# A change to a kernel

A Trainium2 kernel in Tile for eight cores. Each change is traced through the code before it is run; then its result is given, and at the end why.

## The inputs

From the reference program:

~~~python
D_MODEL = 1024
BATCH = 1
SEQ = 256
DEPTH = 2
DEC_BATCH = 1
DEC_SEQ = 256
PAST_LEN = 128
GRID_W = 64
HEAD_DIM = 64
A_HEADS = D_MODEL // 256
A_V_DIM = 2 * HEAD_DIM
A_WIDTH = A_HEADS * A_V_DIM
B_HEADS = D_MODEL // 128
B_WIDTH = B_HEADS * HEAD_DIM
AB_IN = 3 * A_WIDTH + 3 * B_WIDTH
C_HEADS = D_MODEL // HEAD_DIM
C_KV_HEADS = C_HEADS // 4
C_GROUP = C_HEADS // C_KV_HEADS
C_IN = (C_HEADS + 2 * C_KV_HEADS) * HEAD_DIM
ROPE_AXIS_DIM = HEAD_DIM // 2
ROPE_THETA = 10000.0
NA_ROWS_MAX = 8
NA_COLS = 16
Q_BLOCK = 128
D_FF = 2816
NORM_EPS = 1e-6
N_EVEN = (DEPTH + 1) // 2
N_ODD = DEPTH // 2
kernel_name = 'hybrid_diff_na_axial_gqa_macaron_encoder'
~~~

The reference program's inputs, by name, type and shape, before any split over the cores:

~~~text
x_prompt: bfloat16 [1, 256, 1024]
x_sample: bfloat16 [1, 256, 1024]
ffn1_norm: bfloat16 [2, 1024]
ffn1_w_gate: bfloat16 [2, 1024, 2816]
ffn1_w_up: bfloat16 [2, 1024, 2816]
ffn1_w_down: bfloat16 [2, 2816, 1024]
mix_norm: bfloat16 [2, 1024]
ab_w_in: bfloat16 [1, 1024, 3072]
ab_w_out: bfloat16 [1, 1024, 1024]
a_q_norm: bfloat16 [1, 64]
a_k_norm: bfloat16 [1, 64]
a_lambda_q1: bfloat16 [1, 64]
a_lambda_k1: bfloat16 [1, 64]
a_lambda_q2: bfloat16 [1, 64]
a_lambda_k2: bfloat16 [1, 64]
a_sub_norm: bfloat16 [1, 128]
b_q_norm: bfloat16 [1, 64]
b_k_norm: bfloat16 [1, 64]
b_rpb: bfloat16 [1, 8, 15, 31]
c_w_in: bfloat16 [1, 1024, 1536]
c_w_out: bfloat16 [1, 1024, 1024]
c_q_norm: bfloat16 [1, 64]
c_k_norm: bfloat16 [1, 64]
ffn2_norm: bfloat16 [2, 1024]
ffn2_w_gate: bfloat16 [2, 1024, 2816]
ffn2_w_up: bfloat16 [2, 1024, 2816]
ffn2_w_down: bfloat16 [2, 2816, 1024]
final_norm: bfloat16 [2, 1024]
~~~

## The kernel

This version passes the check below.

~~~python
import math
from contextlib import ExitStack
import ml_dtypes
import numpy as np
import concourse.bass as bass
from concourse import mybir
BF = mybir.dt.bfloat16
H16 = mybir.dt.float16
F32 = mybir.dt.float32
F32R = mybir.dt.float32r
ALU = mybir.AluOpType
ACTF = mybir.ActivationFunctionType
AX = mybir.AxisListType
ENG = mybir.EngineType
GROUPS = [list(range(8))]
D, T, NK, TOK = 1024, 256, 8, 32
FF = 352
EPS = 1e-6
ALL = ("core_a", "core_b", "hbm")
KT = [(0, 128), (128, 128), (256, 96)]
def input_shard_spec():
    return {
        "ffn1_w_gate": (None, None, ALL),
        "ffn1_w_up": (None, None, ALL),
        "ffn1_w_down": (None, ALL, None),
        "ffn2_w_gate": (None, None, ALL),
        "ffn2_w_up": (None, None, ALL),
        "ffn2_w_down": (None, ALL, None),
        "b_rpb": (None, ALL, None, None),
        "c_w_out": (None, ALL, None),
    }
def _tables():
    ident = np.eye(128, dtype=np.float32)
    ones = np.full((128, 128), 1.0 / D, np.float32)
    blk = np.zeros((128, 128), np.float32)
    blk[:64, :64] = 1.0 / 64
    blk[64:, 64:] = 1.0 / 64
    ones128 = np.full((128, 128), 1.0 / 128, np.float32)
    rot = np.zeros((128, 128), np.float32)
    for m in range(128):
        if m % 32 < 16:
            rot[m + 16, m] = -1.0
        else:
            rot[m - 16, m] = 1.0
    c = np.arange(64)
    start = np.clip(c - 8, 0, 48)
    win = (c[None, :] >= start[:, None]) & (c[None, :] < start[:, None] + 16)
    m01 = np.tile(win.astype(np.float32), (2, 1))
    mneg = np.where(m01 > 0, 0.0, -1e30).astype(np.float32)
    mats = np.concatenate([ones, blk, ones128, rot, m01, mneg], axis=1)
    t = np.arange(T)
    p = np.arange(128)
    d = p % 64
    inv = (10000.0 ** (-np.arange(0, 32, 2, dtype=np.float32) / 32)).astype(np.float32)
    pos = np.where((d // 32 == 0)[:, None], (t // 64)[None, :], (t % 64)[None, :]).astype(np.float32)
    ang = pos * inv[d % 16][:, None]
    cs = np.concatenate([np.cos(ang), np.sin(ang)], axis=1)
    alibi = np.zeros((8, 128, T), np.float32)
    for r in range(8):
        slope = 2.0 ** (-8.0 * (r // 2 + 1) / 4)
        q = (r % 2) * 128 + np.arange(128)
        alibi[r] = -slope * np.abs(q[:, None] - t[None, :])
    bf = ml_dtypes.bfloat16
    ids = np.concatenate([ident.astype(bf).view(np.uint16), ident.astype(np.float16).view(np.uint16)], axis=1).view(bf)
    late = np.concatenate([mats, cs], axis=1).astype(np.float32)
    return ids, late, alibi.astype(bf)
def kernel(tc, ins, outs):
    nc = tc.nc
    ids_np, late_np, alibi_np = _tables()
    ids_d = nc.inline_tensor(ids_np, name="ids")
    late_d = nc.inline_tensor(late_np, name="latec")
    alibi_d = nc.inline_tensor(alibi_np, name="alibi")
    es = ExitStack()
    with es:
        es.enter_context(tc.manual_schedule(engines={ENG.PE, ENG.Activation, ENG.DVE, ENG.SP}))
        wp = es.enter_context(tc.sbuf_pool(name="wp", bufs=1))
        sb = es.enter_context(tc.sbuf_pool(name="sb", bufs=1))
        ps = es.enter_context(tc.psum_pool(name="ps", bufs=1))
        dr = es.enter_context(tc.tile_pool(name="dr", bufs=1, space=bass.MemoryType.DRAM))
        def psum(shape, tag, dt=F32):
            return ps.tile(shape, dt, name=tag, tag=tag, bufs={"gu": 3, "dn": 4, "ms": 1}[tag])
        nc.scalar.preload_act_table_set("natural_log_exp_and_others")
        xnames = ("x_prompt", "x_sample")
        x_tok = [sb.tile([128, 2, D], BF, name=f"xtok{s}", tag=f"part{s}") for s in range(2)]
        x_own = [sb.tile([TOK, D], BF, name=f"xown{s}", tag=f"u{s + 1}") for s in range(2)]
        def load_x(s):
            nc.sync.dma_start(out=x_tok[s][:], in_=ins[xnames[s]][0, :, :].rearrange("(i p) d -> p i d", p=128))
        load_x(0)
        load_x(1)
        ids = wp.tile([128, 256], BF, name="ids_sb")
        nc.scalar.dma_start(out=ids[:], in_=ids_d[:, :])
        ident, id16 = ids[:, 0:128], ids[:, 128:256].bitcast(H16)
        grow1 = wp.tile([16, 128], BF, name="grow1")
        nc.scalar.dma_start(out=grow1[:], in_=ins["ffn1_norm"][:, :].rearrange("l (k p) -> (l k) p", p=128))
        wgu, wdn = {}, {}
        NW = NK * 2 * FF + 3 * D
        def ffn_views(t):
            return t[:, 0 : NK * 2 * FF].rearrange("p (k c) -> p k c", k=NK), t[:, NK * 2 * FF : NW].rearrange("p (k c) -> p k c", k=3)
        pending = []
        def pump(n, after):
            for i in range(min(n, len(pending))):
                dma = pending.pop(0)()
                if i == 0:
                    tc.add_manual_dep(dma.ins, after.ins.name, mybir.DependencyInfo(mybir.DependencyClass.Sync, mybir.DependencyReason.DATA), reason="weights keep off the exchanges")
        def load_ffn(t, f, l, parts=1, put=lambda f: f()):
            g, d = ffn_views(t)
            step = NK // parts
            for a in range(parts):
                sl = slice(a * step, (a + 1) * step)
                for j, nm in enumerate(("gate", "up")):
                    src = ins[f"ffn{f}_w_{nm}"][l, :, :].rearrange("(k p) c -> p k c", p=128)
                    put(lambda src=src, sl=sl, j=j: nc.sync.dma_start(out=g[:, sl, j * FF : (j + 1) * FF], in_=src[:, sl, :]))
            src = ins[f"ffn{f}_w_down"][l, :, :]
            put(lambda: nc.sync.dma_start(out=d[:, 0:2, :], in_=src[0:256, :].rearrange("(k p) c -> p k c", p=128)))
            put(lambda: nc.sync.dma_start(out=d[0:96, 2, :], in_=src[256:352, :]))
            wgu[f, l], wdn[f, l] = g, d
        stg = wp.tile([128, NW], BF, name="stg", tag="stg")
        big = wp.tile([128, NW], F32R, name="big", tag="big")
        load_ffn(stg, 1, 0, parts=4)
        sg_, sd_ = ffn_views(stg)
        bg_, bd_ = ffn_views(big)
        wgu[1, 0], wdn[1, 0] = bg_, bd_
        latec = wp.tile([128, 640 + 512], F32, name="latec_sb")
        nc.sync.dma_start(out=latec[:], in_=late_d[:, :])
        cs = latec[:, 640:].rearrange("p (a t) -> p a t", a=2)
        matb = wp.tile([128, 256], BF, name="matb")
        nc.gpsimd.tensor_copy(matb[:], latec[:, 384:640])
        rot, m01, mneg = matb[:, 0:128], matb[:, 128:192], matb[:, 192:256]
        matr = wp.tile([128, 384], F32R, name="matr")
        nc.gpsimd.tensor_copy(matr[:], latec[:, 0:384])
        ones, blk, ones128 = (matr[:, i * 128 : (i + 1) * 128] for i in range(3))
        pid_sp = nc.sync.partition_id()
        pid_dv = nc.vector.partition_id()
        par_dv = pid_dv % 2
        for s in range(2):
            nc.sync.dma_start(out=x_own[s][:], in_=ins[xnames[s]][0, bass.ds(pid_sp * TOK, TOK), :])
        head_sp = (pid_sp // 2) * 128
        pid64 = pid_sp * 64
        wab = wp.tile([128, NK, 576], BF, name="wab")
        abw = ins["ab_w_in"][0, :, :].rearrange("(k p) c -> p k c", p=128)
        alibi = wp.tile([128, T], BF, name="alibi_sb")
        wabo = wp.tile([128, 2, D], BF, name="wabo")
        nc.gpsimd.memset(wabo[0:64, 1, :], 0.0)
        def load_ab():
            for dst, off, n in ((0, head_sp, 128), (128, head_sp + 512, 128), (448, pid64 + 1536, 64), (512, pid64 + 2048, 64), (256, head_sp + 1024, 128), (384, pid64 + 2560, 64)):
                nc.sync.dma_start(out=wab[:, :, dst : dst + n], in_=abw[:, :, bass.ds(off, n)])
            nc.sync.dma_start(out=alibi[:], in_=alibi_d[bass.ds(pid_sp, 1), :, :].rearrange("o p t -> (o p) t"))
            nc.sync.dma_start(out=wabo[:, 0, :], in_=ins["ab_w_out"][0, bass.ds(head_sp, 128), :])
            nc.sync.dma_start(out=wabo[64:128, 1, :], in_=ins["ab_w_out"][0, bass.ds(pid64 + 512, 64), :])
        late = {}
        def load_late():
            t = wp.tile([128, 2 * NW], BF, name="late", tag="big")
            o = NW
            wc = t[:, o : o + NK * 320].rearrange("p (k c) -> p k c", k=NK)
            o += NK * 320
            cw = ins["c_w_in"][0, :, :].rearrange("(k p) c -> p k c", p=128)
            hk = (pid_sp // 2) * 64
            for dst, off, n in ((0, pid_sp * 128, 128), (128, hk + 1024, 64), (192, hk + 1024, 64), (256, hk + 1280, 64)):
                pending.append(lambda dst=dst, off=off, n=n: nc.sync.dma_start(out=wc[:, :, dst : dst + n], in_=cw[:, :, bass.ds(off, n)]))
            late["wc"] = wc
            late["wco"] = t[:, o : o + D]
            pending.append(lambda: nc.sync.dma_start(out=late["wco"], in_=ins["c_w_out"][0, :, :]))
            load_ffn(t[:, 0:NW], 2, 1, parts=4, put=pending.append)
        grow2 = wp.tile([80, 128], BF, name="grow2")
        nc.gpsimd.memset(grow2[:], 0.0)
        def load_gains():
            for i, nm in enumerate(("mix_norm", "ffn2_norm", "final_norm")):
                nc.sync.dma_start(out=grow2[i * 16 : (i + 1) * 16, :], in_=ins[nm][:, :].rearrange("l (k p) -> (l k) p", p=128))
            for i, nm in enumerate(("a_q_norm", "a_k_norm", "b_q_norm", "b_k_norm", "c_q_norm", "c_k_norm")):
                nc.sync.dma_start(out=grow2[48 + i : 49 + i, :].rearrange("a (j c) -> a j c", j=2), in_=ins[nm][:, :].unsqueeze(1).to_broadcast([1, 2, 64]))
            nc.sync.dma_start(out=grow2[54:55, :], in_=ins["a_sub_norm"][:, :])
        epst = wp.tile([128, 1], F32, name="epst")
        nc.vector.memset(epst[:], EPS)
        onet = wp.tile([128, 1], F32, name="onet")
        nc.vector.memset(onet[:], 1.0)
        gains = wp.tile([128, 96], F32, name="gains")
        gq = wp.tile([128, 4], F32, name="gq")
        def make_gains(g, c0, n):
            gp = psum([128, n], "ms", BF)
            nc.tensor.transpose(gp[:], g[:], ident[0:n, 0:n])
            nc.vector.tensor_copy(gains[:, c0 : c0 + n], gp[:])
        def make_gq():
            nc.vector.tensor_scalar(gq[:, 0:1], gains[:, 64:65], 0.125, None, ALU.mult)
            nc.vector.tensor_scalar(gq[:, 1:2], gains[:, 66:67], 0.125, None, ALU.mult)
            nc.vector.tensor_scalar(gq[:, 2:3], gains[:, 68:69], 0.125, None, ALU.mult)
            nc.vector.tensor_scalar(gq[:, 3:4], gains[:, 70:71], 0.8, None, ALU.mult)
        def gcol(kind, l):
            return {"ffn1": 0, "mix": 16, "ffn2": 32, "final": 48}[kind] + l * 8
        def gain(kind, l):
            c0 = gcol(kind, l)
            return gains[:, c0 : c0 + 8].unsqueeze(2).to_broadcast([128, 8, TOK])
        neglam = wp.tile([128, 1], F32, name="neglam")
        bbias = wp.tile([128, 2, 256], BF, name="bbias")
        def load_params():
            rp = wp.tile([7, 128], BF, name="rp")
            nc.gpsimd.memset(rp[:], 0.0)
            nc.sync.dma_start(out=rp[:, 49:80], in_=ins["b_rpb"][0, 0, 4:11, :])
            rpd = dr.tile([7, 64 * 128], BF, name="rpd")
            nc.sync.dma_start(out=rpd[:, :].rearrange("r (c n) -> r c n", c=64), in_=rp[:, :].unsqueeze(1).to_broadcast([7, 64, 128]))
            lamr = wp.tile([128, 4, 64], BF, name="lamr")
            for i, nm in enumerate(("a_lambda_q1", "a_lambda_k1", "a_lambda_q2", "a_lambda_k2")):
                nc.sync.dma_start(out=lamr[:, i, :], in_=ins[nm][:, :].to_broadcast([128, 64]))
            braw = wp.tile([128, 2, 4, 64], BF, name="braw")
            base = rpd[:, :]
            for i in range(2):
                for q2 in range(2):
                    src = bass.AP(tensor=base.tensor, offset=base.offset + (3 - 2 * i - q2) * 8192 + 64, ap=[[127, 64], [8192, 4], [1, 64]])
                    nc.sync.dma_start(out=braw[q2 * 64 : (q2 + 1) * 64, i, :, :], in_=src)
            return lamr, braw
        def make_params(lamr, braw):
            lamp = wp.tile([128, 2, 64], F32, name="lamp")
            lams = wp.tile([128, 2], F32, name="lams")
            for i in range(2):
                nc.vector.tensor_tensor(lamp[:, i, :], lamr[:, 2 * i, :], lamr[:, 2 * i + 1, :], ALU.mult)
            nc.vector.tensor_reduce(lams[:], lamp[:], AX.X, ALU.add)
            lame = wp.tile([128, 2], F32, name="lame")
            nc.scalar.activation(lame[:], lams[:], ACTF.Exp)
            nc.vector.scalar_tensor_tensor(neglam[:], lame[:, 1:2], -0.2, lame[:, 0:1], ALU.add, ALU.subtract)
            btmp = wp.tile([128, 8, 64], BF, name="btmp")
            nc.vector.tensor_tensor(btmp[:], braw[:].rearrange("p i r c -> p (i r) c"), m01.unsqueeze(1).to_broadcast([128, 8, 64]), ALU.mult)
            nc.vector.tensor_tensor(bbias[:].rearrange("p i (r c) -> p (i r) c", c=64), btmp[:], mneg.unsqueeze(1).to_broadcast([128, 8, 64]), ALU.add)
        def zeros(shape, nm, dt=H16):
            z = wp.tile(shape, dt, name=nm)
            nc.gpsimd.memset(z[:], 0.0)
            return z
        xs = [None, None]
        def make_x(s):
            xp = psum([128, NK, TOK], "ms", BF)
            for k in range(NK):
                nc.tensor.transpose(xp[:, k, :], x_own[s][:, k * 128 : (k + 1) * 128], ident[0:TOK, 0:TOK])
            x = sb.tile([128, NK, TOK], F32, name=f"x{s}", bufs=2)
            nc.vector.tensor_copy(x[:], xp[:])
            xs[s] = x
        def rsqrt(out, p):
            nc.scalar.activation(out, p, ACTF.Ln, bias=epst[:])
            nc.scalar.activation(out, out, ACTF.Exp, scale=-0.5)
        def first_h(s):
            ssq = sb.tile([128, 2], F32, name=f"ssq{s}")
            junk = sb.tile([128, 2, D], BF, name="junk", tag="hV")
            for i in range(2):
                nc.scalar.activation(junk[:, i, :], x_tok[s][:, i, :], ACTF.Square, accum_out=ssq[:, i : i + 1])
            r = sb.tile([128, 2], F32, name=f"r1{s}")
            nc.scalar.activation(r[:], ssq[:], ACTF.Ln, bias=epst[:], scale=1.0 / D)
            nc.scalar.activation(r[:], r[:], ACTF.Exp, scale=-0.5)
            dg = sb.tile([128, 2, 2, 128], H16, name=f"dg{s}")
            for i in range(2):
                nc.vector.tensor_scalar(dg[:, i, 0, :], ident, r[:, i : i + 1], None, ALU.mult)
                nc.vector.scalar_tensor_tensor(dg[:, i, 1, :], ident, r[:, i : i + 1], dg[:, i, 0, :], ALU.mult, ALU.subtract)
            yield
            hT = sb.tile([128, NK, T], F32R, name=f"hT{s}r", tag=f"hT{s}")
            g0 = gcol("ffn1", 0)
            for b in range(4):
                p = psum([128, 2, T], "dn")
                n = 0
                for kk in range(2):
                    k = 2 * b + kk
                    for i in range(2):
                        for hl in range(2):
                            nc.tensor.matmul(p[:, kk, i * 128 : (i + 1) * 128], x_tok[s][:, i, k * 128 : (k + 1) * 128], dg[:, i, hl, :], start=n == 0, stop=n == 7, skip_group_check=True)
                            n += 1
                if b % 2 == 0:
                    nc.vector.tensor_tensor(hT[:, 2 * b : 2 * b + 2, :], p[:], gains[:, g0 + 2 * b : g0 + 2 * b + 2].unsqueeze(2).to_broadcast([128, 2, T]), ALU.mult)
                else:
                    for kk in range(2):
                        k = 2 * b + kk
                        nc.scalar.activation(hT[:, k, :], p[:, kk, :], ACTF.Copy, scale=gains[:, g0 + k : g0 + k + 1])
            return hT
        def bc(r):
            return r.unsqueeze(1).to_broadcast([128, NK, TOK])
        def mean_sq(sq, n, s):
            p = psum([128, n, NK, TOK], "ms")
            nc.tensor.matmul(p[:].rearrange("p n k t -> p (n k t)"), ones, sq[:].rearrange("p n k t -> p (n k t)"), start=True, stop=True)
            ss = sb.tile([128, n, TOK], F32, name=f"ss{s}{n}")
            nc.vector.tensor_reduce(ss[:], p[:].rearrange("p n k t -> p n t k"), AX.X, ALU.add)
            return ss
        def norm(x, kind, l, s, dt=H16):
            sq = sb.tile([128, 1, NK, TOK], F32R, name=f"sq{s}")
            nc.scalar.activation(sq[:, 0], x[:], ACTF.Square)
            xg = sb.tile([128, NK, TOK], F32, name=f"xg{s}")
            nc.vector.tensor_tensor(xg[:], x[:], gain(kind, l), ALU.mult)
            yield
            ss = mean_sq(sq, 1, s)
            r = sb.tile([128, TOK], F32, name=f"r{s}")
            rsqrt(r[:], ss[:, 0])
            if dt == "hl":
                h32 = sb.tile([128, NK, TOK], F32, name=f"h32{s}")
                nc.vector.tensor_tensor(h32[:], xg[:], bc(r[:]), ALU.mult)
                h = sb.tile([128, 2, NK, TOK], H16, name=f"hhl{s}")
                nc.scalar.copy(h[:, 0], h32[:])
                nc.vector.tensor_tensor(h[:, 1], h32[:], h[:, 0], ALU.subtract)
                return h
            h = sb.tile([128, NK, TOK], dt, name=f"h{s}{dt}")
            nc.vector.tensor_tensor(h[:], xg[:], bc(r[:]), ALU.mult)
            return h
        def norm_twice(x, s):
            sq = sb.tile([128, 2, NK, TOK], F32R, name="sq2")
            nc.scalar.activation(sq[:, 0], x[:], ACTF.Square)
            xg = sb.tile([128, NK, TOK], F32, name=f"xg{s}")
            nc.vector.tensor_tensor(xg[:], x[:], gain("final", 0), ALU.mult)
            nc.scalar.activation(sq[:, 1], xg[:], ACTF.Square)
            xgg = sb.tile([128, NK, TOK], F32, name="xgg")
            nc.vector.tensor_tensor(xgg[:], xg[:], gain("ffn1", 1), ALU.mult)
            yield
            ss = mean_sq(sq, 2, s)
            r = sb.tile([128, 3, TOK], F32, name=f"r3{s}")
            nc.scalar.activation(r[:, 0], ss[:, 0], ACTF.Ln, bias=epst[:])
            nc.scalar.activation(r[:, 1], r[:, 0], ACTF.Exp, scale=-1.0)
            nc.vector.tensor_tensor(r[:, 2], r[:, 1], ss[:, 1], ALU.mult)
            nc.scalar.activation(r[:, 0], r[:, 0], ACTF.Exp, scale=-0.5)
            rsqrt(r[:, 2], r[:, 2])
            nc.vector.tensor_tensor(r[:, 2], r[:, 2], r[:, 0], ALU.mult)
            h = sb.tile([128, NK, TOK], H16, name=f"h{s}{H16}")
            nc.vector.tensor_tensor(h[:], xgg[:], bc(r[:, 2]), ALU.mult)
            y = sb.tile([128, NK, TOK], F32, name=f"x{s}", bufs=2)
            nc.vector.tensor_tensor(y[:], xg[:], bc(r[:, 0]), ALU.mult)
            xs[s] = y
            return h
        def allgather(h, s, hl=False):
            n = NK * (2 if hl else 1)
            hT = sb.tile([128, 8, n, TOK], H16, name=f"hT{s}_{n}", tag=f"hT{s}")
            src = h[:].rearrange("p a k t -> p (a k) t") if hl else h[:]
            with tc.collective(replica_groups=GROUPS, shared_outs=[hT[:]], sems=1, stream=f"ag{s}") as cc:
                inc = cc.remote_dma_broadcast_einops(hT[:], src, remote_sem=cc.sems[0], repeat="R p k t -> S p R k t")
                cc.wait_inc(cc.sems[0], inc, acquire=[hT[:]])
            return hT
        def exchange(part, s):
            got = sb.tile([128, 8, NK * TOK], part.dtype, name=f"got{s}{part.dtype}", tag=f"hT{s}")
            with tc.collective(replica_groups=GROUPS, shared_outs=[got[:]], shared_ins=[part[:]], sems=1, stream=f"rs{s}") as cc:
                inc = cc.remote_dma_broadcast_einops(got[:], part[:], remote_sem=cc.sems[0], rearrange="R p S f -> S p R f")
                cc.wait_inc(cc.sems[0], inc, acquire=[got[:]])
            return got
        def summed(got):
            if got.dtype == F32:
                for n in (4, 2):
                    nc.vector.tensor_tensor(got[:, 0:n, :], got[:, 0:n, :], got[:, n : 2 * n, :], ALU.add)
                nc.vector.tensor_tensor(got[:, 0, :], got[:, 0, :], got[:, 1, :], ALU.add)
                return got[:, 0, :]
            p = psum([128, NK * TOK], "ms")
            for r in range(8):
                nc.tensor.matmul(p[:], id16, got[:, r, :], start=r == 0, stop=r == 7)
            return p[:]
        def residual(s, d, coef):
            x = sb.tile([128, NK, TOK], F32, name=f"x{s}", bufs=2)
            nc.vector.scalar_tensor_tensor(x[:].rearrange("p k t -> p (k t)"), d, coef, xs[s][:].rearrange("p k t -> p (k t)"), ALU.mult, ALU.add)
            xs[s] = x
        def evacuate(part, pt, j):
            o = part[:].rearrange("p s (k t) -> p k s t", t=TOK)[:, 2 * j : 2 * j + 2, :, :]
            i = pt[:].rearrange("p k (s t) -> p k s t", t=TOK)
            for k in range(2):
                if j % 2 == 0:
                    nc.vector.tensor_copy(o[:, k], i[:, k])
                else:
                    nc.scalar.copy(o[:, k], i[:, k])
        def down(s, kparts, dt=H16):
            part = sb.tile([128, 8, NK * TOK], dt, name=f"part{s}{dt}", tag=f"part{s}")
            pts = [psum([128, 2, T], "dn") for _ in range(4)]
            n = len(kparts)
            for ki, (w, mv) in enumerate(kparts):
                for m in range(NK):
                    nc.tensor.matmul(pts[m // 2][:, m % 2, :], w[:, m * 128 : (m + 1) * 128], mv, start=ki == 0 and m % 2 == 0, stop=ki == n - 1, skip_group_check=True)
                    if ki == n - 1 and m % 2 == 1:
                        evacuate(part, pts[m // 2], m // 2)
            return part
        last = [None]
        def swish(s, tiles, first):
            ths, sgs, gts = {}, {}, {}
            for i, p in tiles:
                w = KT[i][1]
                ths[i] = sb.tile([128, T], F32, name=f"th{s}_{i}", tag=f"th{s}_{i}")
                last[0] = nc.scalar.activation(ths[i][0:w, :], p[0:w, 0, :], ACTF.Exp, scale=-1.0)
            for i, p in tiles:
                w = KT[i][1]
                nc.vector.tensor_scalar(ths[i][0:w, :], ths[i][0:w, :], 1e18, None, ALU.min)
            for i, p in tiles:
                w = KT[i][1]
                nc.scalar.activation(ths[i][0:w, :], ths[i][0:w, :], ACTF.Ln, bias=onet[0:w, :])
                nc.scalar.activation(ths[i][0:w, :], ths[i][0:w, :], ACTF.Exp, scale=-1.0)
            for i, p in tiles:
                w = KT[i][1]
                sg = ths[i]
                nc.vector.tensor_tensor(sg[0:w, :], ths[i][0:w, :], p[0:w, 0, :], ALU.mult)
                dt = F32R if first else H16
                gt = sb.tile([128, T], dt, name=f"gt{s}_{i}{dt}", tag=f"gt{s}_{i}")
                if first:
                    nc.vector.tensor_tensor(gt[0:w, :], sg[0:w, :], p[0:w, 1, :], ALU.mult)
                else:
                    nc.vector.scalar_tensor_tensor(gt[0:w, :], sg[0:w, :], 0.0625, p[0:w, 1, :], ALU.mult, ALU.mult)
                gts[i] = gt
            return gts
        def ffn(s, hT, f, l, out):
            g, dn = wgu[f, l], wdn[f, l]
            first = (f, l) == (1, 0)
            gts = {}
            def mv(k):
                return hT[:, k, :] if first else hT[:, :, k, :]
            def gu(i):
                c0, w = KT[i]
                p = psum([128, 2, T], "gu")
                for j in range(2):
                    for k in range(NK):
                        nc.tensor.matmul(p[0:w, j, :], g[:, k, j * FF + c0 : j * FF + c0 + w], mv(k), start=k == 0, stop=k == NK - 1)
                return p
            for i in range(2):
                gts.update(swish(s, [(i, gu(i))], first))
            if not (first and s == 0):
                pump(4, last[0])
            yield
            p = gu(2)
            yield
            gts.update(swish(s, [(2, p)], first))
            kparts = [(dn[0:w, i, :], gts[i][0:w, :]) for i, (c0, w) in enumerate(KT)]
            part = down(s, kparts, F32 if first else H16)
            out.append((part, 0.5 if first else 8.0))
        def token_major(s, hT):
            hV = sb.tile([128, NK, T], H16, name=f"hV{s}", tag="hV")
            for a in range(2):
                dst = hV[:, 4 * a : 4 * a + 4, :].rearrange("p k (r t) -> p k r t", t=TOK)
                src = hT[:].rearrange("p r k t -> p k r t")[:, 4 * a : 4 * a + 4]
                nc.vector.tensor_copy(dst, src)
            return hV
        def softmax_prob(sp, n, nm):
            tg = {"A": "0", "B": "1", "C": nm[-1]}[nm[0]] + nm[1]
            mx = sb.tile([128, n], F32, name=f"mx{nm}", tag=f"mx{tg}")
            nc.vector.tensor_reduce(mx[:], sp, AX.X, ALU.max, negate=True)
            P = sb.tile([128, n, T], H16, name=f"P{nm}", tag=f"P{tg}")
            den = sb.tile([128, n], F32, name=f"den{nm}", tag=f"den{tg}")
            for i in range(n):
                nc.scalar.activation(P[:, i, :], sp[:, i, :], ACTF.Exp, bias=mx[:, i : i + 1], accum_out=den[:, i : i + 1])
            rd = sb.tile([128, n], F32, name=f"rd{nm}", tag=f"rd{tg}")
            nc.vector.reciprocal(rd[:], den[:])
            return P, rd
        def head_rstd(p, n, nm):
            w = n * T
            flat = p[:].rearrange("p a t -> p (a t)")
            tg = nm[0].replace("c", "a")
            sq = sb.tile([128, w], F32R, name=f"hsq{nm}", tag="hsq" + tg)
            nc.scalar.activation(sq[:], flat, ACTF.Square)
            ss = psum([128, w], "dn")
            nc.tensor.matmul(ss[:], blk, sq[:], start=True, stop=True)
            r = sb.tile([128, n, T], F32, name=f"hr{nm}", tag="hr" + tg)
            rsqrt(r[:].rearrange("p a t -> p (a t)"), ss[:])
            return r
        def mix_ab(s, hT, out):
            pa = psum([128, 2, T], "gu")
            for j in range(2):
                for k in range(2 * NK):
                    nc.tensor.matmul(pa[:, j, :], wab[:, k % NK, j * 128 : (j + 1) * 128], hT[:, :, k, :], start=k == 0, stop=k == 2 * NK - 1)
            yield
            pump(4, last[0])
            pb = psum([128, 1, T], "gu")
            for k in range(2 * NK):
                nc.tensor.matmul(pb[:, 0, :], wab[:, k % NK, 448:576], hT[:, :, k, :], start=k == 0, stop=k == 2 * NK - 1)
            yield
            hV = token_major(s, hT)
            pv = psum([128, 2, 192], "gu")
            for i in range(2):
                for k in range(NK):
                    nc.tensor.matmul(pv[:, i, :], hV[:, k, i * 128 : (i + 1) * 128], wab[:, k, 256:448], start=k == 0, stop=k == NK - 1)
            yield
            ra = head_rstd(pa, 2, f"a{s}")
            rb = head_rstd(pb, 1, f"b{s}")
            dyn = bass.ds(par_dv * 128, 128)
            for c in range(2):
                cs_ = slice(c * 64, c * 64 + 64)
                nc.vector.scalar_tensor_tensor(qzA[cs_, c, :], pa[cs_, 0, dyn], gq[cs_, 0:1], ra[cs_, 0, dyn], ALU.mult, ALU.mult)
            kA = sb.tile([128, T], F32, name="kA")
            nc.vector.scalar_tensor_tensor(kA[:], pa[:, 1, :], gains[:, 65:66], ra[:, 1, :], ALU.mult, ALU.mult)
            kB = sb.tile([128, T], F32, name="kB")
            nc.vector.scalar_tensor_tensor(kB[:], pb[:, 0, :], gains[:, 67:68], rb[:, 0, :], ALU.mult, ALU.mult)
            nc.vector.scalar_tensor_tensor(qzB[64:128, :], pb[0:64, 0, :], gq[0:64, 1:2], rb[0:64, 0, :], ALU.mult, ALU.mult)
            v = sb.tile([128, 2, 192], H16, name=f"v{s}")
            pump(4, nc.scalar.copy(v[:], pv[:]))
            sA = psum([128, 2, T], "dn")
            for c in range(2):
                nc.tensor.matmul(sA[:, c, :], qzA[:, c, :], kA[:], start=c == 0, stop=False, skip_group_check=True)
            for c in range(2):
                nc.tensor.matmul(sA[:, c, :], ident, alibi[:], start=False, stop=True, skip_group_check=True)
            sB = psum([128, 2, T], "dn")
            for i in range(2):
                nc.tensor.matmul(sB[:, i, :], qzB[:, i * 128 : (i + 1) * 128], kB[:], start=i == 0, stop=False, skip_group_check=True)
            for i in range(2):
                nc.tensor.matmul(sB[:, i, :], ident, bbias[:, i, :], start=False, stop=True, skip_group_check=True)
            PA, rdA = softmax_prob(sA, 2, f"A{s}")
            c1 = sb.tile([128, 1], F32, name=f"c1{s}")
            nc.vector.tensor_tensor(c1[:], rdA[:, 1:2], neglam[:], ALU.mult)
            t1 = sb.tile([128, T], F32, name="t1")
            nc.vector.tensor_scalar(t1[:], PA[:, 1, :], c1[:], None, ALU.mult)
            at = sb.tile([128, T], H16, name=f"at{s}")
            nc.vector.scalar_tensor_tensor(at[:], PA[:, 0, :], rdA[:, 0:1], t1[:], ALU.mult, ALU.add)
            PB, rdB = softmax_prob(sB, 2, f"B{s}")
            for i in range(2):
                nc.vector.tensor_scalar(PB[:, i, :], PB[:, i, :], rdB[:, i : i + 1], None, ALU.mult)
            yield
            tp = psum([128, 2, 384], "dn", H16)
            for kt in range(2):
                nc.tensor.transpose(tp[:, kt, 0:128], at[:, kt * 128 : (kt + 1) * 128], id16)
                for i in range(2):
                    nc.tensor.transpose(tp[:, kt, 128 + i * 128 : 256 + i * 128], PB[:, i, kt * 128 : (kt + 1) * 128], id16)
            pT = sb.tile([128, 2, 384], H16, name=f"pT{s}", tag=f"pTc{s}0")
            nc.vector.tensor_copy(pT[:, 0, :], tp[:, 0, :])
            nc.scalar.copy(pT[:, 1, :], tp[:, 1, :])
            oA = psum([128, 128], "dn")
            for kt in range(2):
                nc.tensor.matmul(oA[:], v[:, kt, 0:128], pT[:, kt, 0:128], start=kt == 0, stop=kt == 1)
            oB = psum([128, T], "dn")
            for kt in range(2):
                nc.tensor.matmul(oB[:], v[:, kt, 64:192], pT[:, kt, 128:384], start=kt == 0, stop=kt == 1)
            sq = sb.tile([128, 128], F32R, name="osq")
            nc.scalar.activation(sq[:], oA[:], ACTF.Square)
            nc.scalar.copy(bT[s][64:128, :], oB[64:128, :])
            so = psum([128, 128], "ms")
            nc.tensor.matmul(so[:], ones128, sq[:], start=True, stop=True)
            ro = sb.tile([128, 128], F32, name="ro")
            rsqrt(ro[:], so[:])
            nc.vector.scalar_tensor_tensor(aT[s][:, dyn], oA[:], gq[:, 3:4], ro[:], ALU.mult, ALU.mult)
            out.append((down(s, [(wabo[:, 1, :], bT[s][:]), (wabo[:, 0, :], aT[s][:])]), 1.0))
        def mix_c(s, hT, out):
            wc, wco = late["wc"], late["wco"]
            pq = psum([128, 2, T], "gu")
            for j in range(2):
                for k in range(NK):
                    nc.tensor.matmul(pq[:, j, :], wc[:, k, j * 128 : (j + 1) * 128], hT[:, :, k, :], start=k == 0, stop=k == NK - 1)
            yield
            hV = token_major(s, hT)
            yield
            pv = psum([128, 2, 64], "gu")
            for i in range(2):
                for k in range(NK):
                    nc.tensor.matmul(pv[:, i, :], hV[:, k, i * 128 : (i + 1) * 128], wc[:, k, 256:320], start=k == 0, stop=k == NK - 1)
            yield
            r = head_rstd(pq, 2, f"c{s}")
            qg = sb.tile([128, 2, T], H16, name="qg")
            nc.scalar.activation(qg[:, 0, :], pq[:, 0, :], ACTF.Copy, scale=gq[:, 2:3])
            nc.scalar.activation(qg[:, 1, :], pq[:, 1, :], ACTF.Copy, scale=gains[:, 69:70])
            pr = psum([128, 2, T], "dn")
            nc.tensor.matmul(pr[:].rearrange("p a t -> p (a t)"), rot, qg[:].rearrange("p a t -> p (a t)"), start=True, stop=True)
            u1 = sb.tile([128, 2, T], F32, name="u1")
            nc.vector.tensor_tensor(u1[:], qg[:], cs[:, 0, :].unsqueeze(1).to_broadcast([128, 2, T]), ALU.mult)
            u2 = sb.tile([128, 2, T], F32, name="u2")
            nc.vector.tensor_tensor(u2[:], pr[:], cs[:, 1, :].unsqueeze(1).to_broadcast([128, 2, T]), ALU.mult)
            nc.vector.tensor_tensor(u1[:], u1[:], u2[:], ALU.add)
            kC = sb.tile([128, T], H16, name="kC")
            nc.vector.tensor_tensor(kC[:], u1[:, 1, :], r[:, 1, :], ALU.mult)
            for hd in range(2):
                hs = slice(hd * 64, hd * 64 + 64)
                nc.vector.tensor_tensor(qzC[s][hs, hd, :], u1[hs, 0, :], r[hs, 0, :], ALU.mult)
                nc.scalar.copy(vz[s][:, :, hd, hs], pv[:])
            Ps = []
            for hd in range(2):
                S = psum([128, 2, T], "dn")
                for i in range(2):
                    nc.tensor.matmul(S[:, i, :], qzC[s][:, hd, i * 128 : (i + 1) * 128], kC[:], start=True, stop=True)
                P, rd = softmax_prob(S, 2, f"C{s}{hd}")
                for i in range(2):
                    nc.vector.tensor_scalar(P[:, i, :], P[:, i, :], rd[:, i : i + 1], None, ALU.mult)
                Ps.append(P)
            yield
            tps = []
            for hd in range(2):
                tp = psum([128, 2, T], "dn", H16)
                for kt in range(2):
                    for i in range(2):
                        nc.tensor.transpose(tp[:, kt, i * 128 : (i + 1) * 128], Ps[hd][:, i, kt * 128 : (kt + 1) * 128], id16)
                pT = sb.tile([128, 2, T], H16, name=f"pTc{s}{hd}", tag=f"pTc{s}{hd}")
                nc.vector.tensor_copy(pT[:, 0, :], tp[:, 0, :])
                nc.scalar.copy(pT[:, 1, :], tp[:, 1, :])
                tps.append(pT)
            oT = sb.tile([128, T], H16, name=f"oT{s}")
            o = psum([128, T], "dn")
            for n, (hd, kt) in enumerate(((0, 0), (0, 1), (1, 0), (1, 1))):
                nc.tensor.matmul(o[:], vz[s][:, kt, hd, :], tps[hd][:, kt, :], start=n == 0, stop=n == 3)
            nc.scalar.copy(oT[:], o[:])
            out.append((down(s, [(wco, oT[:])]), 1.0))
        def finish(s):
            y = yield from norm(xs[s], "final", 1, s, BF)
            yp = psum([TOK, NK, 128], "gu", BF)
            for k in range(NK):
                nc.tensor.transpose(yp[:, k, :], y[:, k, :], ident)
            ys = sb.tile([TOK, D], BF, name=f"ys{s}")
            nc.vector.tensor_copy(ys[:, 0:512], yp[:].rearrange("t k d -> t (k d)")[:, 0:512])
            nc.scalar.copy(ys[:, 512:1024], yp[:].rearrange("t k d -> t (k d)")[:, 512:1024])
            yo = wp.tile([TOK, 8, D], BF, name=f"yo{s}", tag=("stg", "w11")[s])
            with tc.collective(replica_groups=GROUPS, shared_outs=[yo[:]], sems=1, stream=f"ag{s}") as cc:
                inc = cc.remote_dma_broadcast_einops(yo[:], ys[:], remote_sem=cc.sems[0], repeat="R t d -> S t R d")
                cc.wait_inc(cc.sems[0], inc, acquire=[yo[:]])
            nc.sync.dma_start(out=outs[s][0, :, :].rearrange("(r t) d -> t r d", t=TOK), in_=yo[:])
        STAGES = [("ffn1", 0), ("mix", 0), ("ffn2", 0), ("ffn1", 1), ("mix", 1), ("ffn2", 1)]
        def stream(s):
            hT = yield from first_h(s)
            yield
            for n, (stage, l) in enumerate(STAGES):
                out = []
                if stage == "mix":
                    yield from (mix_ab if l == 0 else mix_c)(s, hT, out)
                else:
                    yield from ffn(s, hT, int(stage[3]), l, out)
                part, coef = out[0]
                got = exchange(part, s)
                hook(s, n)
                yield
                residual(s, summed(got), coef)
                if n == 5:
                    yield from finish(s)
                    return
                nxt, nl = STAGES[n + 1]
                hl = (nxt, nl) == ("mix", 0)
                if (stage, l) == ("ffn2", 0):
                    h = yield from norm_twice(xs[s], s)
                else:
                    h = yield from norm(xs[s], nxt, nl, s, "hl" if hl else H16)
                hT = allgather(h, s, hl=hl)
                yield
        def hook(s, n):
            if (s, n) == (0, 0):
                pass
            if (s, n) == (1, 0):
                load_late()
                make_params(*praw)
        aT = [zeros([128, T], f"aT{s}") for s in range(2)]
        bT = [zeros([128, T], f"bT{s}") for s in range(2)]
        qzA = zeros([128, 2, 128], "qzA", F32)
        qzB = zeros([128, T], "qzB", F32)
        qzC = [zeros([128, 2, T], f"qzC{s}") for s in range(2)]
        vz = [zeros([128, 2, 2, 128], f"vz{s}") for s in range(2)]
        def conv(a, pool=False):
            sl = slice(2 * a, 2 * a + 2)
            if pool:
                nc.gpsimd.tensor_copy(bg_[:, sl, :], sg_[:, sl, :])
            else:
                nc.vector.tensor_copy(bg_[:, sl, 0:FF], sg_[:, sl, 0:FF])
                nc.scalar.copy(bg_[:, sl, FF : 2 * FF], sg_[:, sl, FF : 2 * FF])
        load_gains()
        load_ab()
        make_gains(grow1, 0, 16)
        streams = [stream(0), stream(1)]
        def run(order):
            for c in order:
                next(streams[int(c)], None)
        run("01")
        conv(0)
        conv(1)
        run("0")
        conv(2, pool=True)
        conv(3, pool=True)
        nc.gpsimd.tensor_copy(bd_[:, 0:2, :], sd_[:, 0:2, :])
        nc.gpsimd.tensor_copy(bd_[0:96, 2, :], sd_[0:96, 2, :])
        run("1")
        w11 = wp.tile([128, NW], BF, name="w11", tag="w11")
        stg2 = wp.tile([128, NW], BF, name="stg2", tag="stg")
        praw = load_params()
        load_ffn(stg2, 2, 0, parts=4, put=pending.append)
        load_ffn(w11, 1, 1, parts=4, put=pending.append)
        run("000")
        make_gains(grow2, 16, 80)
        make_gq()
        for s in range(2):
            make_x(s)
        run("10101")
        F = "0101010101"
        MIX = "0101" + "00" + "111" + "0" + "1" + "00" + "1"
        run(MIX + F + F + MIX + F + "11")
~~~

## The check

Each version is built for the chip and then run in the instruction-level simulator with its race detector on. The run must end, and the outputs must be finite and agree with the reference within bounds. A version can fail by a data race, a semaphore race, a deadlock, NaN or inf, wrong values, a read of memory that it has not written, or a refusal by the build. The simulator fills memory that was never written with NaN and refuses most reads of bytes that still belong to an earlier tile. Tile gives a tile its slot at its first write; tiles of one tag take their slots in the order in which the code first writes them, while other ready work may be reordered; a deadlock over slots is found when the kernel is built. The race detector takes semaphore waits and drains, with what follows from them, as order. Queue order serves between TensorE's matmuls and transposes, except in the row-tile case below; on another engine it does not order a compute instruction's write after an earlier compute instruction's read, whatever the distance. It also counts as data races, when nothing orders them, two engines on one PSUM bank and 32-partition quadrant, reads included; two matmuls from different row tiles of one tiling mode into one bank and quadrant; and two Pool instructions in which different Q7 cores both read or both write the same 16 partitions, the cores being counted from each operand's start partition. A wait on an engine's compute instruction covers its earlier compute instructions. Most reads of SBUF or PSUM bytes last written under another tensor's name are refused, padding included.

## Change 1, to the kernel above

~~~diff
--- before.py
+++ after.py
@@ -400,11 +400,12 @@
                     for k in range(NK):
                         nc.tensor.matmul(p[0:w, j, :], g[:, k, j * FF + c0 : j * FF + c0 + w], mv(k), start=k == 0, stop=k == NK - 1)
                 return p
-            for i in range(2):
-                gts.update(swish(s, [(i, gu(i))], first))
+            gts.update(swish(s, [(0, gu(0))], first))
+            p = gu(1)
+            yield
+            gts.update(swish(s, [(1, p)], first))
             if not (first and s == 0):
                 pump(4, last[0])
-            yield
             p = gu(2)
             yield
             gts.update(swish(s, [(2, p)], first))
@@ -416,7 +417,8 @@
             for a in range(2):
                 dst = hV[:, 4 * a : 4 * a + 4, :].rearrange("p k (r t) -> p k r t", t=TOK)
                 src = hT[:].rearrange("p r k t -> p k r t")[:, 4 * a : 4 * a + 4]
-                nc.vector.tensor_copy(dst, src)
+                copied = nc.vector.tensor_copy(dst, src)
+            pump(4, copied)
             return hV
         def softmax_prob(sp, n, nm):
             tg = {"A": "0", "B": "1", "C": nm[-1]}[nm[0]] + nm[1]
@@ -446,19 +448,18 @@
                 for k in range(2 * NK):
                     nc.tensor.matmul(pa[:, j, :], wab[:, k % NK, j * 128 : (j + 1) * 128], hT[:, :, k, :], start=k == 0, stop=k == 2 * NK - 1)
             yield
-            pump(4, last[0])
             pb = psum([128, 1, T], "gu")
             for k in range(2 * NK):
                 nc.tensor.matmul(pb[:, 0, :], wab[:, k % NK, 448:576], hT[:, :, k, :], start=k == 0, stop=k == 2 * NK - 1)
-            yield
             hV = token_major(s, hT)
+            ra = head_rstd(pa, 2, f"a{s}")
+            yield
             pv = psum([128, 2, 192], "gu")
             for i in range(2):
                 for k in range(NK):
                     nc.tensor.matmul(pv[:, i, :], hV[:, k, i * 128 : (i + 1) * 128], wab[:, k, 256:448], start=k == 0, stop=k == NK - 1)
-            yield
-            ra = head_rstd(pa, 2, f"a{s}")
             rb = head_rstd(pb, 1, f"b{s}")
+            yield
             dyn = bass.ds(par_dv * 128, 128)
             for c in range(2):
                 cs_ = slice(c * 64, c * 64 + 64)
@@ -480,6 +481,7 @@
                 nc.tensor.matmul(sB[:, i, :], qzB[:, i * 128 : (i + 1) * 128], kB[:], start=i == 0, stop=False, skip_group_check=True)
             for i in range(2):
                 nc.tensor.matmul(sB[:, i, :], ident, bbias[:, i, :], start=False, stop=True, skip_group_check=True)
+            yield
             PA, rdA = softmax_prob(sA, 2, f"A{s}")
             c1 = sb.tile([128, 1], F32, name=f"c1{s}")
             nc.vector.tensor_tensor(c1[:], rdA[:, 1:2], neglam[:], ALU.mult)
@@ -508,6 +510,7 @@
             sq = sb.tile([128, 128], F32R, name="osq")
             nc.scalar.activation(sq[:], oA[:], ACTF.Square)
             nc.scalar.copy(bT[s][64:128, :], oB[64:128, :])
+            yield
             so = psum([128, 128], "ms")
             nc.tensor.matmul(so[:], ones128, sq[:], start=True, stop=True)
             ro = sb.tile([128, 128], F32, name="ro")
@@ -522,13 +525,13 @@
                     nc.tensor.matmul(pq[:, j, :], wc[:, k, j * 128 : (j + 1) * 128], hT[:, :, k, :], start=k == 0, stop=k == NK - 1)
             yield
             hV = token_major(s, hT)
+            r = head_rstd(pq, 2, f"c{s}")
             yield
             pv = psum([128, 2, 64], "gu")
             for i in range(2):
                 for k in range(NK):
                     nc.tensor.matmul(pv[:, i, :], hV[:, k, i * 128 : (i + 1) * 128], wc[:, k, 256:320], start=k == 0, stop=k == NK - 1)
             yield
-            r = head_rstd(pq, 2, f"c{s}")
             qg = sb.tile([128, 2, T], H16, name="qg")
             nc.scalar.activation(qg[:, 0, :], pq[:, 0, :], ACTF.Copy, scale=gq[:, 2:3])
             nc.scalar.activation(qg[:, 1, :], pq[:, 1, :], ACTF.Copy, scale=gains[:, 69:70])
@@ -545,11 +548,15 @@
                 hs = slice(hd * 64, hd * 64 + 64)
                 nc.vector.tensor_tensor(qzC[s][hs, hd, :], u1[hs, 0, :], r[hs, 0, :], ALU.mult)
                 nc.scalar.copy(vz[s][:, :, hd, hs], pv[:])
-            Ps = []
+            Ps, Ss = [], []
             for hd in range(2):
                 S = psum([128, 2, T], "dn")
                 for i in range(2):
                     nc.tensor.matmul(S[:, i, :], qzC[s][:, hd, i * 128 : (i + 1) * 128], kC[:], start=True, stop=True)
+                Ss.append(S)
+            yield
+            for hd in range(2):
+                S = Ss[hd]
                 P, rd = softmax_prob(S, 2, f"C{s}{hd}")
                 for i in range(2):
                     nc.vector.tensor_scalar(P[:, i, :], P[:, i, :], rd[:, i : i + 1], None, ALU.mult)
@@ -565,6 +572,7 @@
                 nc.vector.tensor_copy(pT[:, 0, :], tp[:, 0, :])
                 nc.scalar.copy(pT[:, 1, :], tp[:, 1, :])
                 tps.append(pT)
+            yield
             oT = sb.tile([128, T], H16, name=f"oT{s}")
             o = psum([128, T], "dn")
             for n, (hd, kt) in enumerate(((0, 0), (0, 1), (1, 0), (1, 1))):
@@ -657,5 +665,7 @@
             make_x(s)
         run("10101")
         F = "0101010101"
-        MIX = "0101" + "00" + "111" + "0" + "1" + "00" + "1"
-        run(MIX + F + F + MIX + F + "11")
+        MIX = "00100101" + "0101" + "11" + "01011"
+        run(MIX + F + F + MIX)
+        assert not pending
+        run(F + "11")
~~~

### Trace

1. The hunks, in diff order.
- `ffn`: swish of tile 0, then `gu(1)`, a yield, swish of tile 1 and the pump; tag "gu", `last`, `pending`.
- `token_major`: `copied` plus `pump(4, copied)`; SP DMAs, now also from `mix_c`.
- `mix_ab`: first pump and two yields removed; `ra` before `pv`, `rb` before a yield; new yields after the `sB` matmuls and after the `bT` copy. Tags gu, dn, hsqa, hra, hV, osq.
- `mix_c`: `r` earlier; both `S` tiles before a new yield; a yield after `tps`.
- Run order: new MIX, and `assert not pending`.

2. Step counts. An ffn stage has 2 own yields plus 3 in `stream` and `norm`, so 5 (f1..f5), unchanged. New `mix_ab` has six yields: after `pa`, `ra`, `rb`, `sB`, `PB` and `bT`; with 3 that is 9 (m1..m9). `mix_c`: after `pq`, `r`, `pv`, `Ss`, `Ps` and `tps`, also 9 (c1..c9). The string "00100101"+"0101"+"11"+"01011" holds 5+2+0+2=9 zeros and 3+2+2+3=10 ones. After "000" and "10101" stream 0 stands at m1 and stream 1 at f4, a lag of 2. Each MIX therefore cuts the lag by one: 2, 1, 0. The last F gives each stream its 5 steps; the trailing "11" meets an exhausted generator, and `next(..., None)` absorbs that. The count is consistent.

3. First MIX unrolled: 0:m1, 0:m2, 1:f4, 0:m3, 0:m4, 1:f5, 0:m5, 1:m1, 0:m6, 1:m2, 0:m7, 1:m3, 1:m4, 1:m5, 0:m8, 1:m6, 0:m9, 1:m7, 1:m8. Since PE, ACT, DVE and SP keep code order, the question for every tag is whether a tile is first written while all slots hold tiles still to be read later in that order.
- gu (3): 0 holds `pa`, `pb`, `pv` after m3, exactly 3. In between, 1:f4 and 1:f5 take only "ms". All three are last read in m4 (`qzA`, `kA`, `kB`, `qzB`, `v`), before 1:m1 writes its `pa`. The same holds for stream 1 through m4.
- dn (4): `ss` dies inside m2 and m3. `sA`, `sB` live from m4 to m5, across 1:f5, which takes no dn. `oA` lives from m6 to m7; 1:m2 adds one `ss`. In 0:m7 `aT` reads `oA` before `down` takes four dn tiles, and by then `ss` has been read by `rsqrt`.
- ms (1): `so`, `summed` and `mean_sq` each begin and end inside one step.

4. Shared single-slot SBUF tags in that order.
- hra (longer-lived now): 0 writes in m2, last reads in m4; 1:m2 is later. hrb: m3 to m4, likewise.
- hV: 0:m2 to 0:m3, then 1:m2 to 1:m3.
- osq now crosses a yield: 0:m6 to 0:m7; 1:m6 comes after 0:m7.
- `kA`, `kB`, `t1` stay inside one step. `qzA` and `qzB` are fixed tiles written by DVE and read by PE in m4; the later writer 1:m4 is a tracked dependency.
No cycle over slots here.

5. Second MIX, lag 1: 0:c1, 0:c2, 1:f5, 0:c3, 0:c4, 1:c1, 0:c5, 1:c2, 0:c6, 1:c3, 0:c7, 1:c4, 1:c5, 1:c6, 0:c8, 1:c7, 0:c9, 1:c8, 1:c9.
- `pq`, `pv` last read in 0:c4, before 1:c1.
- hra: 0:c2 to 0:c4 (`r[:, 1, :]`, `r[hs, 0, :]`), before 1:c2. hV: 0:c2 to 0:c3, before 1:c2.
- dn in c4: `pr`, `S0`, `S1`, three. `S0` and `S1` cross 1:c1, which uses only gu, and are read in 0:c5. 1:c4 runs after 0:c7's `down` has been evacuated.
- Ps use tags P0s and P1s; `tps` use pTc{s}{hd}, separate per stream.
`qg`, `u1`, `u2` and `kC` end within c4, since both S matmuls precede the yield.

6. Does the shrinking lag hurt the F parts? `norm_twice` uses unindexed `sq2` and `xgg`, written in f4 and read in f5. At lag 1 the first F runs 0:f1, 1:m9, 0:f2, 1:f1, 0:f3, 1:f2, 0:f4, 1:f3, 0:f5, 1:f4. So 0:f5 precedes 1:f4 and the slots are free; lag 0 would have broken this, but it starts only at the last F. There `finish` calls `norm`, whose tags carry `s`. gu in the last F: `0p1` with `1p0`, `1p1` makes 3; 0:f2 has swished `0p1` before it writes `0p2`, and 1:f2 likewise. dn is never carried across an f3.

7. Pending weights. 20 entries for `stg2` and `w11`; 1:f2 pops 4 (16). Hook (1,0) appends 4+1+10=15 (31). Then 0:m2, 0:m4, 1:m2, 1:m4 pop 4 each (15), so `stg2` and `w11` are wholly issued before 0:f1 of ffn2. First F: 0:f2 (11), 1:f2 (7). Second F: 0:f2 (3), 1:f2 (0). Thus `wc`, `wco` and the ffn2 layer-1 weights are issued before 0:c1, and the assertion holds. In c2 `pump` iterates zero times.

8. Slots of those loads: `late` has tag "big", whose last reader is 1:f3's `down`, ahead of any of its DMAs. `stg2` follows the conversions that read `stg`. `yo0` and `yo1` come after the last readers of `stg2` and `w11`. The manual dependence now points at a DVE copy already traced, so SP waits only backwards. The Trainium skill's DMA page says data is safe only on the full semaphore increment; the Tile dependency on the tile supplies that wait.

9. PSUM conflicts. In m2 ACT squares `pa` while PE fills `pb`, different live tiles and hence different banks. In m4 ACT copies `pv` while DVE reads `pa`, `pb`. By the Trainium skill's PSUM page two engines on one bank and quadrant collide; within one tile, such as `pa` read by ACT (`Square`) then DVE, the bank tracking orders them. The `S` tile's second `start=True` clears bits but not data, and nothing adds to the first half afterwards.

10. First reads: `bbias`, `neglam` come from `make_params` at 1:f3, before 0:m4; `gq` and gains precede "10101". Collectives keep the per-stream order rs, ag, issued in one order on all cores; their library code is not printed. 1:m8 waits on an exchange issued just before it, which costs time only.

11. Nothing found stands as a fault. The riskiest access is the reuse of `sq2`/`xgg` at lag 1, closed by 0:f5 preceding 1:f4 in F. The forecast is a pass, with remaining doubt in unseen collective ordering.

Verdict before the run: it passes the check (chance of passing: 88 in 100).

### Result

The version passed the check.

## Why change 1 passed

A near version read memory that it had not written, or went out of bounds:

~~~text
concourse.bass_interp.WorkerFailure: Worker process crashed during simulation: 1 (exit code 1), 2 (exit code 1), 3 (exit code 1), 4 (exit code 1), 7 (exit code 1), 8 (exit code 1)
Worker 1 raised RuntimeError: Attempt to read data for sbuf tensor late_629 (id: 78) accessed memory that's potentially conflicting with
- big_119 (line 118, id: 13)
(The other workers' errors are in this exception's `raised`, and on stderr.)
~~~

From that version to this one:

~~~diff
--- before.py
+++ after.py
@@ -418,5 +418,6 @@
                 dst = hV[:, 4 * a : 4 * a + 4, :].rearrange("p k (r t) -> p k r t", t=TOK)
                 src = hT[:].rearrange("p r k t -> p k r t")[:, 4 * a : 4 * a + 4]
-                nc.vector.tensor_copy(dst, src)
+                copied = nc.vector.tensor_copy(dst, src)
+            pump(4, copied)
             return hV
         def softmax_prob(sp, n, nm):
@@ -666,3 +667,5 @@
         F = "0101010101"
         MIX = "00100101" + "0101" + "11" + "01011"
-        run(MIX + F + F + MIX + F + "11")
+        run(MIX + F + F + MIX)
+        assert not pending
+        run(F + "11")
~~~

The place most likely to break was the supply of late weights. `pending` holds 35 transfers in all: 20 for `stg2` and `w11`, 15 from `load_late`. Each must be popped before code that reads its bytes is traced.

In this version the pops are 4 in stream 1's first `ffn`, 16 in the two `mix_ab` runs (`pump(4, copied)` and the `v` copy's pump), and 15 in the next four `ffn` runs: 35. `assert not pending` after the second `MIX` confirms it.

The near version lacks `pump(4, copied)`. Only 8 pops come from `mix_ab`, so 28 are made and 7 remain when the last `F` starts. The popped late entries are `wc`, `wco`, and `gate`, `up`, `gate` for the first chunks. The 7 left, five `gate` and `up` chunks and both `down` parts of ffn2, layer 1, are not yet issued when stream 0 starts that stage. `gu(0)` reads `g[:, k, ...]` before that stage's own pump, so from `k` = 4 it reads bytes of `late` last written as `big`, which share tag "big". The message names exactly `late_629` and `big_119`; that its read is this matmul is likely, as no instruction is named.

The rule, from the message and the check: most reads of SBUF or PSUM bytes last written under another tensor's name are refused. The kernel before the change was protected by `pump(4, last[0])` in `mix_ab`.

The trace in hindsight. The forecast was right. Step 7 decides it: 16, 31, 15, 11, 7, 3, 0 recounts correctly, with the last pump taking the 3 left, and it names the assertion. Step 8 adds that `late` takes its slot after the last reader of `big`. Step 11 calls the `sq2`/`xgg` reuse the riskiest access; that closure is correct, but the near run shows that the pop count was where a variant actually failed. Step 10 rests on collective code that is not printed; the pass settles that doubt for the simulator, not for a chip.

To carry over. When a change moves or removes calls that drain a queue of deferred loads, recount the pops against the entries up to the first instruction that reads each loaded buffer, especially where that buffer reuses another tile's tag.
